# A change to a kernel

A Trainium2 kernel in Tile for eight cores. Each change is traced through the code before it is run; then its result is given, and at the end why.

## The inputs

From the reference program:

~~~python
D_MODEL = 1024
BATCH = 1
SEQ = 1024
DEPTH = 1
CONV_W = D_MODEL
CONV_K = 3
M_HEADS = 8
M_V = D_MODEL
M_DV = M_V // M_HEADS
M_DK = M_DV // 2
M_QK = M_HEADS * M_DK
QK_CONV_K = 4
CHUNK = 64
P_HEADS = 8
N_KEYS = 128
N_EXPERTS = N_KEYS * N_KEYS
P_TOPK = 16
P_DQ = 256
P_DKH = P_DQ // 2
P_BLOCK = 128
EPS = 1e-6
_IN_SIZES = (CONV_W, CONV_W, CONV_W, M_QK, M_QK, M_V, M_V, M_HEADS, M_HEADS, D_MODEL, D_MODEL)
IN_WIDTH = sum(_IN_SIZES)
SPLIT_IDX = tuple(int(s) for s in np.cumsum(_IN_SIZES)[:-1])
kernel_name = "hybrid_conv_mlstm_peer_block"
_drawn_inputs = setup_float32
def setup_float32(seed: int = 0) -> dict:
    key = jax.random.key(0)
    ks = jax.random.split(key, 24)
    L, D = DEPTH, D_MODEL
    def nrm(k, shape, scale):
        return jax.random.normal(k, shape, jnp.float32) * scale
    return {
        "x": nrm(ks[0], (BATCH, SEQ, D), 1.0),
        "c": nrm(ks[1], (BATCH, D), 1.0),
        "w_ada": nrm(ks[2], (L, D, 6 * D), 0.2 * D ** -0.5),
        "b_ada": nrm(ks[3], (L, 6 * D), 0.02),
        "norm1_pre": 1.0 + nrm(ks[4], (L, D), 0.05),
        "norm1_post": 1.0 + nrm(ks[5], (L, D), 0.05),
        "w_in": nrm(ks[6], (L, D, IN_WIDTH), D ** -0.5),
        "conv_a_w": nrm(ks[7], (L, CONV_K, CONV_W), CONV_K ** -0.5),
        "conv_qk_w": nrm(ks[8], (L, QK_CONV_K, 2 * M_QK), QK_CONV_K ** -0.5),
        "b_igate": nrm(ks[9], (L, M_HEADS), 0.1),
        "b_fgate": jnp.linspace(3.0, 6.0, M_HEADS, dtype=jnp.float32)[None, :] + nrm(ks[10], (L, M_HEADS), 0.1),
        "mh_norm_w": 1.0 + nrm(ks[11], (L, M_V), 0.05),
        "w_branch_a": nrm(ks[12], (L, CONV_W, D), CONV_W ** -0.5),
        "w_branch_m": nrm(ks[13], (L, M_V, D), M_V ** -0.5),
        "w_out": nrm(ks[14], (L, D, D), D ** -0.5),
        "norm2_pre": 1.0 + nrm(ks[15], (L, D), 0.05),
        "norm2_post": 1.0 + nrm(ks[16], (L, D), 0.05),
        "peer_wq": nrm(ks[17], (L, D, P_HEADS * P_DQ), D ** -0.5),
        "peer_subkeys": nrm(ks[18], (L, P_HEADS, 2, N_KEYS, P_DKH), P_DKH ** -0.5),
        "peer_u": nrm(ks[19], (L, N_EXPERTS, D), D ** -0.5),
        "peer_v": nrm(ks[20], (L, N_EXPERTS, D), D ** -0.5),
    }
def setup_float32(seed=0):
    import zlib
    import numpy as np
    out = dict(_drawn_inputs(seed))
    spreads = {}
    factors = {'norm1_pre': 3.208,
     'norm1_post': 4.194,
     'b_igate': 200.0,
     'mh_norm_w': 7.074,
     'norm2_post': 8.0}
    for name, (base, spread) in spreads.items():
        noise = np.random.default_rng([zlib.crc32(name.encode()), seed]).standard_normal(out[name].shape)
        drawn = base * np.exp(spread * noise) if base else spread * noise
        out[name] = __import__('jax').numpy.asarray(drawn.astype(out[name].dtype))
    for name, factor in factors.items():
        out[name] = (out[name] * factor).astype(out[name].dtype)
    return out
def setup_inputs():
    return {k: jnp.asarray(v).astype(jnp.bfloat16) for k, v in setup_float32(0).items()}
~~~

## The kernel

This version passes the check below. Parts that the changes do not touch are left out, as marked.

~~~python
import math
import concourse.bass as bass
import concourse.tile as tile
from concourse import mybir
from concourse.kernels.custom_comms.mesh import tile_mesh_allgather_device, tile_mesh_alltoall_device
AL = mybir.AluOpType
AF = mybir.ActivationFunctionType
F32 = mybir.dt.float32
F32R = mybir.dt.float32r
F16 = mybir.dt.float16
BF = mybir.dt.bfloat16
I32 = mybir.dt.int32
AX = mybir.AxisListType
RG = [list(range(8))]
KB = 1024
EPS = 1e-6
LN32 = math.log(32.0)
CORES = ("core_a", "core_b", "hbm")
def input_shard_spec():
    return {
        "peer_u": (None, CORES, None),
        "peer_v": (None, CORES, None),
        "w_ada": (None, CORES, None),
    }
def dbg(name, ap):
    pass
def kernel(tc, ins, outs):
    nc = tc.nc
    pid = nc.partition_id()
    V, S, G, PE = nc.vector, nc.scalar, nc.gpsimd, nc.tensor
    with tc.sbuf_pool(name="big", bufs=1) as big, tc.psum_pool(name="ps", bufs=4) as ps:
        uid = [0]
        def T(shape, dtype, off, name):
            return big.tile(shape, dtype, name=name, offset=int(off))
        def PB(tag, dtype=F32, width=None):
            uid[0] += 1
            return ps.tile([128, width or (2048 // mybir.dt.size(dtype))], dtype, name=f"ps{uid[0]}", tag=tag)
        HIT = [(T([128, 8, n, 128], F16, 2 * k0 * KB, f"HI{k0}"), k0) for k0, n in ((0, 2), (2, 2), (4, 4))]
        LOT = [(T([128, 8, 4, 128], F16, (16 + 2 * k0) * KB, f"LO{k0}"), k0) for k0 in (0, 4)]
        def kt_of(tiles, k):
            t_, k0 = [p for p in tiles if p[1] <= k][-1]
            return t_[:, :, k - k0, :]
        WADA = T([128, 16, 128], BF, 64 * KB, "WADA")
        WADB = T([128, 32, 128], BF, 56 * KB, "WADB")
        WA = T([128, 8, 1024], BF, 80 * KB, "WA")
        WM = T([128, 8, 1024], BF, 96 * KB, "WM")
        WO = T([128, 8, 1024], BF, 112 * KB, "WO")
        WIN = T([128, 8, 1040], BF, 128 * KB, "WIN")
        SMALL = 176.5 * KB
        cur = [SMALL]
        def A(shape, dtype, name):
            n = 1
            for s in shape[1:]:
                n *= s
            b = (n * mybir.dt.size(dtype) + 31) // 32 * 32
            t = T(shape, dtype, cur[0], name)
            cur[0] += b
            assert cur[0] <= 207.5 * KB, (name, cur[0] / KB)
            return t
        p1 = [144.5 * KB]
        def P1(shape, dtype, name):
            n = 1
            for s in shape[1:]:
                n *= s
            b = (n * mybir.dt.size(dtype) + 31) // 32 * 32
            t = T(shape, dtype, p1[0], name)
            p1[0] += b
            assert p1[0] <= SMALL, (name, p1[0] / KB)
            return t
# ... lines 70 to 76 left out
        XO = T([128, 1024], BF, 76 * KB, "XO")
        cb = A([128, 1], BF, "cb")
        WIF = A([128, 8, 16], BF, "WIF")
        gb = A([128, 2], BF, "gb")
        wada_r = ins["w_ada"][0].rearrange("p (j n) -> p j n", n=128)
        def ld(**kw):
            return tc.keep_in_program_order(nc.sync.dma_start(**kw))
        def queue_behind(ins_, other):
            tc.add_manual_dep(ins_.ins, other.ins.name,
                              mybir.DependencyInfo(mybir.DependencyClass.NoSync, mybir.DependencyReason.DATA),
                              reason="issue order")
        def lnexp():
            return tc.keep_in_program_order(S.preload_act_table_set("natural_log_exp_and_others"))
        ld(out=cb[:], in_=ins["c"][:, bass.ds(pid * 128, 128)].rearrange("o p -> p o"))
        ld(out=XO[:], in_=ins["x"][0][bass.ds(pid * 128, 128), :])
        ld(out=WADA[:], in_=wada_r[:, 0:16, :])
        ld(out=rows[56:64, :], in_=vec("norm1_pre", 128))
        ld(out=rows[8:56, :], in_=vec("b_ada", 128))
        wr = ins["w_in"][0].rearrange("(k p) n -> p k n", p=128)
        def win(dst, src, w):
            ld(out=WIN[:, :, dst : dst + w], in_=wr[:, :, bass.ds(src, w)])
        def after(dst, src):
            return V.tensor_copy(dst, src)
        win(0, pid * 64 + 3072, 64)
        win(64, pid * 64 + 3584, 64)
        wsq = lambda n: ins[n][0].rearrange("(k p) n -> p k n", p=128)
        identf = A([128, 128], F32, "identf")
        G.memset(identf[:], 1.0)
        G.affine_select(out=identf[:], in_=identf[:], pattern=[[-1, 128]], base=0, channel_multiplier=1,
                        compare_op=AL.is_equal, fill=0.0)
        onesf = A([128, 128], F32, "onesf")
        G.memset(onesf[:], 1.0)
        triuf = A([128, 128], F32, "triuf")
        triu_c = G.affine_select(out=triuf[:], in_=onesf[:], pattern=[[1, 128]], base=0, channel_multiplier=-1,
                        compare_op=AL.is_ge, fill=0.0)
        queue_behind(G.dma_start(out=rows2[91:95, 0:64], in_=ins["conv_qk_w"][0][:, bass.ds(pid * 64, 64)]), triu_c)
        queue_behind(G.dma_start(out=rows2[91:95, 64:128], in_=ins["conv_qk_w"][0][:, bass.ds(pid * 64 + 512, 64)]), triu_c)
        queue_behind(G.dma_start(out=rows2[88:91, :], in_=ins["conv_a_w"][0][:, bass.ds(pid * 128, 128)]), triu_c)
        queue_behind(G.dma_start(out=gb[:, 0:1], in_=ins["b_igate"][:, bass.ds(pid, 1)].to_broadcast([128, 1])), triu_c)
        queue_behind(G.dma_start(out=gb[:, 1:2], in_=ins["b_fgate"][:, bass.ds(pid, 1)].to_broadcast([128, 1])), triu_c)
        identb = A([128, 128], BF, "identb")
        cst_b = V.tensor_copy(identb[:], identf[:])
        identh = A([128, 128], F16, "identh")
        cst_h = V.tensor_copy(identh[:], identf[:])
        triuh = A([128, 128], F16, "triuh")
        V.tensor_copy(triuh[:], triuf[:])
        onesh = A([128, 128], F16, "onesh")
        V.memset(onesh[:], 1.0)
        onesr = A([128, 128], F32R, "onesr")
# ... lines 126 to 135 left out
        eps_c, leps_c, lhalf_c, one_c = (cst[:, j : j + 1] for j in range(4))
        S.preload_act_table_set("natural_log_exp_and_others")
        cc_ = A([128, 1], F32, "cc_")
        cpc = V.tensor_copy(cc_[:], cb[:])
        queue_behind(cpc, cst_b)
        queue_behind(cpc, cst_h)
        se = A([128, 1], F32, "se")
        se_exp = S.activation(out=se[:], in_=cc_[:], func=AF.Exp, scale=-1.0)
        V.tensor_scalar(out=se[:], in0=se[:], scalar1=1.0, scalar2=None, op0=AL.add)
        V.reciprocal(se[:], se[:])
        V.tensor_mul(out=se[:], in0=se[:], in1=cc_[:])
        sil = A([128, 2], F16, "sil")
        V.tensor_copy(sil[:, 0:1], se[:])
        V.tensor_tensor(out=sil[:, 1:2], in0=se[:], in1=sil[:, 0:1], op=AL.subtract)
        def ada_part(W, n, name, stream=None):
            pa = PB("a")
            for j in range(n):
                PE.matmul(pa[:, 2 * j : 2 * j + 2], lhsT=W[:, j, :], rhs=sil[:], start=True, stop=True)
            mine = A([128, n], F32, name + "m")
            red = V.tensor_reduce(out=mine[:], in_=pa[:, 0 : 2 * n].rearrange("p (j two) -> p j two", two=2), axis=AX.X, op=AL.add)
            every = A([128, 8, n], F32, name + "e")
            tile_mesh_allgather_device(tc, every[:], mine[:], "R p f -> S p R f", replica_groups=RG, stream=stream)
            out = A([128, n], F32, name)
            return (mine, red), out, lambda: V.tensor_reduce(out=out[:], in_=every[:].rearrange("p r n -> p n r"), axis=AX.X, op=AL.add)
        (ada1m, ada1_red), ada1, ada1_sum = ada_part(WADA, 16, "ada1")
        after(WIN[0:1, 0, 128:129], ada1m[0:1, 0:1])
        win(128, pid * 128 + 4096, 128)
        ld(out=WIF[:], in_=wr[:, :, 6144:6160])
        ada1_sum()
        sqj = T([128, 1024], BF, 78 * KB, "sqj")
        ssx = A([128, 1], F32, "ssx")
        rsx = A([128, 1], F32, "rsx")
        queue_behind(S.activation(out=sqj[:], in_=XO[:], func=AF.Square, accum_out=ssx[:]), se_exp)
        S.activation(out=rsx[:], in_=ssx[:], func=AF.Ln, scale=1.0 / 1024, bias=eps_c)
        S.activation(out=rsx[:], in_=rsx[:], func=AF.Exp, scale=-0.5)
        dg = A([128, 128], F32, "dg")
        dgi = V.tensor_scalar(out=dg[:], in0=identf[:], scalar1=rsx[:, 0:1], scalar2=None, op0=AL.mult)
        queue_behind(ada1_red, dgi)
        pr = PB("a")
        PE.matmul(pr[:, 0:128], lhsT=onesf[:], rhs=dg[:], start=True, stop=True)
        rst = A([128, 128], F32, "rst")
        S.copy(rst[:], pr[:, 0:128])
        pxo = PB("b", BF)
        for k in range(8):
            PE.transpose(pxo[:, k * 128 : (k + 1) * 128], XO[:, k * 128 : (k + 1) * 128], identb[:])
        xn = T([128, 8, 128], F32, 80 * KB, "xn")
        V.tensor_tensor(out=xn[:], in0=pxo[:].rearrange("p (a b) -> p a b", a=8), in1=rst[:].unsqueeze(1).to_broadcast([128, 8, 128]), op=AL.mult)
        xoT = A([128, 8, 128], BF, "xoT")
        pt = PB("a", BF)
# ... lines 185 to 194 left out
        tmpa = A([128, 8], F32, "tmpa")
        V.tensor_tensor(out=B1, in0=ada1[:, 0:8], in1=cols[:, 8:16], op=AL.add)
        V.tensor_tensor(out=tmpa[:], in0=ada1[:, 8:16], in1=cols[:, 16:24], op=AL.add)
        V.scalar_tensor_tensor(out=A1, in0=tmpa[:], scalar=1.0, in1=cols[:, 56:64], op0=AL.add, op1=AL.mult)
        h32 = T([128, 8, 128], F32, 84 * KB, "h32")
        HL = [T([128, n, 128], F16, (88 + k0 / 4) * KB, f"HL{k0}") for k0, n in ((0, 2), (2, 2), (4, 4))]
        hl = lambda k: HL[min(k // 2, 2)][:, k if k < 2 else k - 2 if k < 4 else k - 4, :]
        HL2 = [T([128, 4, 128], F16, (124 + j) * KB, f"HL2{j}") for j in range(2)]
        def affine(eng, out, k):
            if eng is S:
                S.activation(out=out, in_=xn[:, k, :], func=AF.Identity, scale=A1[:, k : k + 1], bias=B1[:, k : k + 1])
            else:
                return eng.tensor_scalar(out=out, in0=xn[:, k, :], scalar1=A1[:, k : k + 1], scalar2=B1[:, k : k + 1],
                                         op0=AL.mult, op1=AL.add)
        last_h32 = None
        for k in range(8):
            r_ = affine(S if k in (1, 3, 6) else V, hl(k), k)
        gate = after(WIN[0:1, 0, 272:273], HL[2][0:1, 0, 0:1])
        win(272, pid * 128 + 5120, 128)
        for k in range(8):
            r_ = affine(S if k in (2, 5, 7) else V, h32[:, k, :], k)
            if k not in (2, 5, 7):
                queue_behind(r_, gate)
                last_h32 = r_
        tc.keep_in_program_order(S.copy(xoT[:], pxo[:].rearrange("p (a b) -> p a b", a=8)))
        pidv = V.partition_id()
        for j in range(2):
            wif = V.tensor_copy(WIN[:, :, 256 + j : 257 + j], WIF[:, :, bass.ds(pidv + 8 * j, 1)])
            queue_behind(wif, last_h32)
        for src, k0 in zip(HL, (0, 2, 4)):
            n = 4 if k0 == 4 else 2
            V.tensor_tensor(out=HL2[k0 // 4][:, k0 % 4 : k0 % 4 + n, :], in0=h32[:, k0 : k0 + n, :], in1=src[:], op=AL.subtract)
        flat = lambda t: t[:].rearrange("p r k t -> p r (k t)")
        gath = [(flat(dst), src[:].rearrange("p k t -> p (k t)")) for src, (dst, _) in zip(HL + HL2, HIT + LOT)]
        with tc.collective(replica_groups=RG, shared_outs=[o for o, _ in gath], sems=5) as cc:
            incs = [cc.remote_dma_broadcast_einops(o, i_, remote_sem=cc.sems[n], repeat="R p f -> S p R f")
                    for n, (o, i_) in enumerate(gath)]
            for n, (o, _) in enumerate(gath):
                cc.wait_inc(cc.sems[n], incs[n], acquire=[o])
        def half(dst, name, n, src=None):
            for j in range(n):
                w = 8 // n
                if src is not None:
                    after(dst[0:1, j * w, 0:1], src)
                ld(out=dst[:, j * w : (j + 1) * w, :], in_=wsq(name)[:, j * w : (j + 1) * w, :])
        after(WIN[0:1, 0, 656:657], HL2[1][0:1, 0, 0:1])
        for dst, src in ((656, pid * 128), (784, pid * 128 + 2048), (912, pid * 128 + 1024)):
            win(dst, src, 128)
        HF = T([128, 8, 8, 128], F32R, 80 * KB, "HF")
        WF = T([128, 3, 8, 128], F32R, 112 * KB, "WF")
        def proj(col, w, fine, tag, hook=None):
            res = [PB(tag), PB(tag)]
            for k in range(8) if fine is None else (0, 1, 4, 5, 2, 6, 3, 7):
                for hh in range(2):
                    r_ = slice(4 * hh, 4 * hh + 4)
                    if fine is None:
                        l_, m_ = WIN[:, k, col : col + w], kt_of(HIT, k)[:, r_, :]
                    else:
                        l_, m_ = WF[:, fine, k, :], HF[:, r_, k, :]
                    mm = PE.matmul(res[hh][0:w, :], lhsT=l_, rhs=m_, start=(k == 0), stop=(k == 7))
                    if fine == 0:
                        queue_behind(mm, ab_mm)
                if hook is not None and k == 1:
                    hook()
            return res
        off_uq = p1[0]
        uq = P1([128, 1040], F16, "uq")
        V.memset(uq[:, 0:3], 0.0)
        vt = P1([128, 8, 128], F16, "vt")
        ifs = A([128, 8, 2], F32, "ifs")
        pqk = [PB("a") for _ in range(2)]
        pv = [PB("b") for _ in range(4)]
        for ks in ((0, 1), (2, 3), (4, 5, 6, 7)):
            for k in ks:
                for hh in range(2):
                    tc.keep_in_program_order(PE.matmul(pqk[hh][:], lhsT=WIN[:, k, 0:128], rhs=kt_of(HIT, k)[:, 4 * hh : 4 * hh + 4, :],
                                                       start=(k == 0), stop=(k == 7)))
            for g in range(4):
                for j in range(2):
                    for k in ks:
                        tc.keep_in_program_order(PE.matmul(pv[g][:, j * 130 : j * 130 + 130], lhsT=kt_of(HIT, k)[:, g * 2 + j, :],
                                                           rhs=WIN[:, k, 128:258], start=(k == 0 and j == 0),
                                                           stop=(k == 7 and j == 1)))
            if ks[0] == 2:
                pt2 = PB("a", BF)
                PE.transpose(pt2[:, 0:128], rows2[:], identb[:])
                cols2 = A([128, 96], F32, "cols2")
                cols2_c = V.tensor_copy(cols2[:], pt2[:, 0:96])
        dq = [T([128, 128], BF, 46 * KB + 256 * j, f"dq{j}") for j in range(4)]
        for j in range(4):
            G.tensor_tensor(out=dq[j][:], in0=identf[:], in1=cols2[:, 91 + j : 92 + j].to_broadcast([128, 128]), op=AL.mult)
        w64 = A([128, 3], F32, "w64")
        G.tensor_scalar(out=w64[:], in0=cols2[:, 88:91], scalar1=1.0 / 64, scalar2=None, op0=AL.mult)
        dw = [T([128, 128], F32R, 47 * KB + 512 * j, f"dw{j}") for j in range(3)]
        for j in range(3):
            G.tensor_tensor(out=dw[j][:], in0=identf[:], in1=w64[:, j : j + 1].to_broadcast([128, 128]), op=AL.mult)
        for hh in range(2):
            S.copy(uq[:, 3 + hh * 512 : 3 + (hh + 1) * 512], pqk[hh][:])
        for g in range(4):
            pvv = pv[g][:, 0:260].rearrange("p (j c) -> p j c", j=2)
            S.copy(vt[:, 2 * g : 2 * g + 2, :], pvv[:, :, 0:128])
            V.tensor_copy(ifs[:, 2 * g : 2 * g + 2, :], pvv[:, :, 128:130])
        gbf = A([128, 2], F32, "gbf")
        queue_behind(V.tensor_copy(gbf[:], gb[:]), cols2_c)
        gt = A([128, 8, 8], F32, "gt")
        ip, fp, t0, t1, lf, lx, acl = (gt[:, j, :] for j in range(7))
        V.tensor_copy(ip, ifs[:, :, 0])
        V.tensor_copy(fp, ifs[:, :, 1])
        V.tensor_scalar(out=ip, in0=ip, scalar1=gbf[:, 0:1], scalar2=None, op0=AL.add)
        V.tensor_scalar(out=fp, in0=fp, scalar1=gbf[:, 1:2], scalar2=None, op0=AL.add)
        S.activation(out=t0, in_=fp, func=AF.Abs)
        S.activation(out=t0, in_=t0, func=AF.Exp, scale=-1.0)
        gate_ln = S.activation(out=t0, in_=t0, func=AF.Ln, bias=one_c)
        V.tensor_scalar(out=t1, in0=fp, scalar1=0.0, scalar2=None, op0=AL.min)
        V.tensor_tensor(out=lf, in0=t1, in1=t0, op=AL.subtract)
        V.tensor_tensor_scan(out=lx, data0=lf, data1=lf, initial=0.0, op0=AL.add, op1=AL.bypass)
        tho = P1([128, 1024], F16, "tho")
        dbg("lf", lf)
        V.tensor_tensor(out=lx, in0=lx, in1=lf, op=AL.subtract)
        po_ = [PB("a"), PB("a")]
        def o_mm(ks):
            for k in ks:
                for hh in range(2):
                    tc.keep_in_program_order(PE.matmul(po_[hh][:], lhsT=WIN[:, k, 272:400], rhs=kt_of(HIT, k)[:, 4 * hh : 4 * hh + 4, :],
                                                       start=(k == 0), stop=(k == 7)))
        o_mm(range(5))
        pB = PB("a")
        tc.keep_in_program_order(PE.matmul(pB[:, 0:8], lhsT=triuf[:], rhs=lf, start=True, stop=False))
        tc.keep_in_program_order(PE.matmul(pB[:, 0:8], lhsT=onesf[:], rhs=lx, start=False, stop=True))
        o_mm(range(5, 8))
        for hh in range(2):
            queue_behind(S.activation(out=tho[:, hh * 512 : (hh + 1) * 512], in_=po_[hh][:], func=AF.Tanh, scale=0.5), gate_ln)
        AB = A([128, 16], F32, "AB")
        ac = AB[:, 0:8]
        V.tensor_copy(AB[:, 8:16], pB[:, 0:8])
        V.tensor_tensor(out=ac, in0=ip, in1=pB[:, 0:8], op=AL.subtract)
        acl_i = V.tensor_scalar(out=acl, in0=ac, scalar1=-LN32, scalar2=None, op0=AL.add)
        MR = P1([128, 1024], F32, "MR")
        mR = P1([128, 1024], F32, "mR")
        pAB = PB("a")
        ab_mm = tc.keep_in_program_order(PE.matmul(pAB[0:16, 0:128], lhsT=AB[:], rhs=identf[:], start=True, stop=True))
        ABr = A([16, 128], F32, "ABr")
        abr_i = V.tensor_copy(ABr[:], pAB[0:16, 0:128])
        queue_behind(abr_i, acl_i)
        wfc = queue_behind(S.copy(WF[:, 0, :, :], WIN[:, :, 656:784]), gate_ln)
        queue_behind(S.copy(WF[:, 1, :, :], WIN[:, :, 784:912]), gate_ln)
        for k in range(8):
            hf_i = (G if k < 4 else V).tensor_tensor(out=HF[:, :, k, :], in0=kt_of(HIT, k), in1=kt_of(LOT, k), op=AL.add)
            if k >= 4:
                queue_behind(hf_i, abr_i)
        queue_behind(V.tensor_copy(WF[:, 2, :, :], WIN[:, :, 912:1040]), hf_i)
        ABd = tc.dram_tile([16, 128], F32, name="ABd")
        ld(out=ABd, in_=ABr[:])
        for j, dst in enumerate((MR, mR)):
            ld(out=dst[:], in_=ABd[8 * j : 8 * j + 8, :].rearrange("(o a) b -> o (a b)", o=1).to_broadcast([128, 1024]))
        ld(out=WADB[:], in_=wada_r[:, 16:48, :])
        ld(out=rows3[0:8, :], in_=vec("norm1_post", 128))
        ld(out=rows3[8:16, :], in_=vec("norm2_pre", 128))
        ld(out=rows3[16:24, :], in_=vec("norm2_post", 128))
        ld(out=rows3[24:25, :], in_=ins["mh_norm_w"][:, bass.ds(pid * 128, 128)])
        for dst, src in ((400, pid * 128 + 7184), (528, pid * 128 + 6160)):
            win(dst, src, 128)
        scan_i = V.tensor_tensor_scan(out=MR[:], data0=MR[:], data1=zc[:].to_broadcast([128, 1024]), initial=0.0, op0=AL.max, op1=AL.max)
        queue_behind(scan_i, hf_i)
        dbg("MR", MR[:])
        qkc = P1([128, 1024], F16, "qk_")
        kt = P1([64, 1024], F16, "k_")
        qk = [qkc[0:64, :], kt[:]]
        th = P1([128, 512], F16, "th")
        for hh in range(2):
            pc = PB("b")
            for j in range(4):
                tc.keep_in_program_order(PE.matmul(pc[:], lhsT=dq[j][:], rhs=uq[:, hh * 512 + j : hh * 512 + j + 512], start=(j == 0), stop=(j == 3)))
            S.activation(out=th[:], in_=pc[:], func=AF.Tanh, scale=0.5)
            queue_behind(V.scalar_tensor_tensor(out=qkc[:, hh * 512 : (hh + 1) * 512], in0=th[:], scalar=1.0, in1=pc[:], op0=AL.add, op1=AL.mult), hf_i)
        ld(out=kt[:], in_=qkc[64:128, :])
        UN = [T([128, 4, 1024], BF, (64 + 8 * (j % 2)) * KB, f"UN{j}") for j in range(4)]
        ur = ins["peer_u"][0].rearrange("(b p) d -> p b d", p=128)
        for j in range(2):
            ld(out=UN[j][:], in_=ur[:, 4 * j : 4 * j + 4, :])
        half(WA, "w_branch_a", 2)
        half(WM, "w_branch_m", 2)
        half(WO, "w_out", 2)
        pass
        pass
        Wt = P1([128, 36 * 128], F16, "Wt")
        md = P1([128, 128], F32, "md")
        WO_ = [i * 8 * 128 - 128 * (i * (i - 1) // 2) for i in range(8)]
        for i in range(8):
            b, o = i * 128, WO_[i]
            V.tensor_scalar(out=md[:], in0=MR[:, b : b + 128], scalar1=ac[:, i : i + 1], scalar2=None, op0=AL.max)
            S.activation(out=Wt[:, o : o + 128], in_=md[:], func=AF.Exp, scale=-1.0, bias=acl[:, i : i + 1])
            if i < 7:
                S.activation(out=Wt[:, o + 128 : o + 1024 - b], in_=MR[:, b + 128 :], func=AF.Exp, scale=-1.0, bias=acl[:, i : i + 1])
            last_wt = V.tensor_tensor(out=Wt[:, o : o + 128], in0=Wt[:, o : o + 128], in1=triuh[:], op=AL.mult)
        queue_behind(V.tensor_tensor(out=mR[:], in0=mR[:], in1=MR[:], op=AL.add), last_wt)
        for hh in range(2):
            sl = slice(hh * 512, (hh + 1) * 512)
            S.activation(out=mR[:, sl], in_=mR[:, sl], func=AF.Exp, scale=-2.0, bias=leps_c)
        pt3_ = PB("a", BF)
        PE.transpose(pt3_[:, 0:128], rows3[:], identb[:])
        cols3 = A([128, 25], F32, "cols3")
        V.tensor_copy(cols3[:], pt3_[:, 0:25])
        _, ada2, ada2_sum = ada_part(WADB, 32, "ada2", "o")
        c32 = T([128, 1024], F32, 32 * KB, "c32")
        up = T([128, 1032], F32R, 36 * KB, "up")
        cv = T([128, 1024], F32, 41 * KB, "cv")
        off_ya = cur[0]
        YA = A([128, 8, 128], F16, "YA")
        V.tensor_copy(up[:, 0:2], zc[:].to_broadcast([128, 2]))
        for hh, pp in enumerate(proj(656, 128, 0, "b")):
            S.copy(c32[:, hh * 512 : (hh + 1) * 512], pp[:])
        for hh, pp in enumerate(proj(784, 128, 1, "b")):
            V.tensor_tensor(out=up[:, 2 + hh * 512 : 2 + (hh + 1) * 512], in0=pp[:], in1=c32[:, hh * 512 : (hh + 1) * 512],
                            op=AL.mult)
        pbb = proj(912, 128, 2, "b")
        for hh in range(2):
            pcv = PB("a")
            for j in range(3):
                PE.matmul(pcv[:], lhsT=dw[j][:], rhs=up[:, hh * 512 + j : hh * 512 + j + 512], start=(j == 0), stop=(j == 2))
            S.copy(cv[:, hh * 512 : (hh + 1) * 512], pcv[:])
        num, den = [], []
        Pt = [T([128, 512], F16, off_uq + j * KB, f"Pt{j}") for j in range(2)] + [P1([128, 512], F16, f"Pt{j}") for j in range(2, 4)]
        n_ = 0
        for hh in range(2):
            num.append(PB("b"))
            den.append(PB("b"))
            for i in range(4 * hh + 4):
                P = Pt[n_ % 4]
                n_ += 1
                b = i * 128
                lo = max(b, hh * 512)
                w = (hh + 1) * 512 - lo
                o = lo - hh * 512
                wo = WO_[i] + lo - b
                psc = PB("a")
                PE.matmul(psc[:, 0:w], lhsT=qk[1][:, b : b + 128], rhs=qk[0][:, lo : lo + w], start=True, stop=True)
                V.tensor_tensor(out=P[:, 0:w], in0=psc[:, 0:w], in1=Wt[:, wo : wo + w], op=AL.mult)
                st, sp = i == 0, i == 4 * hh + 3
                PE.matmul(num[hh][:, o:512], lhsT=vt[:, i, :], rhs=P[:, 0:w], start=st, stop=sp)
                PE.matmul(den[hh][:, o:512], lhsT=onesh[:], rhs=P[:, 0:w], start=st, stop=sp)
            if hh == 0:
                for h2_, pp in enumerate(pbb):
                    V.tensor_tensor(out=YA[:, 4 * h2_ : 4 * h2_ + 4, :], in0=pp[:].rearrange("p (s t) -> p s t", s=4),
                                    in1=cv[:, h2_ * 512 : (h2_ + 1) * 512].rearrange("p (s t) -> p s t", s=4), op=AL.mult)
                YAR = A([128, 8, 128], F16, "YAR")
                tile_mesh_alltoall_device(tc, YAR[:], YA[:], replica_groups=RG)
        nt = [T([128, 512], F32, (16 + 2 * j) * KB, f"nt{j}") for j in range(2)]
        lse = lnexp()
        off_ym = cur[0]
        YM = A([128, 8, 128], F16, "YM")
        last_ym = None
        def norm(hh):
            nonlocal last_ym
            sl = slice(hh * 512, (hh + 1) * 512)
            sq = T([128, 512], F32R, 20 * KB, f"sq{hh}")
            e1 = T([128, 512], F32, 22 * KB, f"e1{hh}")
            fl = T([128, 512], F32, (24 + 2 * hh) * KB, f"fl{hh}")
            S.activation(out=sq[:], in_=num[hh][:], func=AF.Square, scale=128.0 ** -0.5)
            S.activation(out=e1[:], in_=den[hh][:], func=AF.Square, scale=EPS ** 0.5)
            pq = PB("a")
            tc.keep_in_program_order(PE.matmul(pq[:], lhsT=onesr[:], rhs=sq[:], start=True, stop=True))
            V.scalar_tensor_tensor(out=fl[:], in0=mR[:, sl], scalar=1e19, in1=e1[:], op0=AL.min, op1=AL.max)
            V.scalar_tensor_tensor(out=fl[:], in0=pq[:], scalar=1e-18, in1=fl[:], op0=AL.add, op1=AL.add)
            queue_behind(S.activation(out=fl[:], in_=fl[:], func=AF.Ln), lse)
            S.activation(out=fl[:], in_=fl[:], func=AF.Exp, scale=-0.5)
            V.tensor_tensor(out=nt[hh][:], in0=num[hh][:], in1=fl[:], op=AL.mult)
            V.scalar_tensor_tensor(out=nt[hh][:], in0=tho[:, sl], scalar=1.0, in1=nt[hh][:], op0=AL.add, op1=AL.mult)
            last_ym = V.tensor_scalar(out=YM[:, 4 * hh : 4 * hh + 4, :], in0=nt[hh][:].rearrange("p (s t) -> p s t", s=4),
                            scalar1=cols3[:, 24:25], scalar2=0.5, op0=AL.mult, op1=AL.mult)
        norm(0)
        res_ga = proj(528, 128, None, "a", lambda: norm(1))
        YMR = A([128, 8, 128], F16, "YMR")
        tile_mesh_alltoall_device(tc, YMR[:], YM[:], replica_groups=RG)
        adb = A([128, 4, 8], F32, "adb")
        queue_behind(ada2_sum(), last_ym)
        V.tensor_tensor(out=adb[:].rearrange("p j r -> p (j r)"), in0=ada2[:], in1=cols[:, 24:56], op=AL.add)
        V.tensor_tensor(out=G1, in0=adb[:, 0, :], in1=cols3[:, 0:8], op=AL.mult)
        V.tensor_copy(B2, adb[:, 1, :])
        V.scalar_tensor_tensor(out=A2, in0=adb[:, 2, :], scalar=1.0, in1=cols3[:, 8:16], op0=AL.add, op1=AL.mult)
        V.tensor_tensor(out=G2, in0=adb[:, 3, :], in1=cols3[:, 16:24], op=AL.mult)
        YG = T([128, 8, 2, 128], F16, 28 * KB, "YG")
        YGR = A([128, 8, 2, 128], F16, "YGR")
        for kind, col in ((0, 528), (1, 400)):
            for hh, pp in enumerate(proj(col, 128, None, "a") if kind else res_ga):
                S.activation(out=YG[:, 4 * hh : 4 * hh + 4, kind, :], in_=pp[:].rearrange("p (s t) -> p s t", s=4),
                             func=AF.Tanh, scale=0.5)
        tile_mesh_alltoall_device(tc, YGR[:].rearrange("p s c t -> p s (c t)"), YG[:].rearrange("p s c t -> p s (c t)"),
                                  replica_groups=RG)
        U = T([128, 8, 2048], BF, 32 * KB, "U")
        def u_part(j, behind=None):
            for blk in range(4 * j, 4 * j + 4):
                pu = PB("b" if j == 3 else "a", BF)
                for k in range(8):
                    t_ = PE.transpose(pu[:, k * 128 : (k + 1) * 128], UN[j][:, blk % 4, k * 128 : (k + 1) * 128], identb[:])
                    if behind is not None and k == 0:
                        queue_behind(t_, behind)
                on_act = blk in (8, 9, 10, 12) if behind is not None else blk % 2
                eng = S.copy if on_act else V.tensor_copy
                cp = eng(U[:, :, blk * 128 : (blk + 1) * 128], pu[:].rearrange("p (k e) -> p k e", k=8))
                if behind is not None:
                    queue_behind(cp, last_rs if on_act else last_h2)
        SKN = T([128, 16, 128], BF, 160 * KB, "SKN")
        ld(out=SKN[:], in_=ins["peer_subkeys"][0].rearrange("h c n d -> n (h c) d"))
        for j in range(2):
            u_part(j)
            ld(out=UN[j + 2][:], in_=ur[:, 4 * j + 8 : 4 * j + 12, :])
        WQ = T([128, 8, 2048], BF, 0, "WQ")
        half(WQ, "peer_wq", 4, YGR[0:1, 0, 0, 0:1])
        q4 = 128 * KB
        MH = T([128, 8, 128], F16, q4, "MH")
        mt = [T([128, 512], F32, q4 + 4 * KB + 2 * KB * j, f"mt{j}") for j in range(4)]
        pAs, pMs = [PB("b") for _ in range(2)], [PB("b") for _ in range(2)]
        for pps, Wt_, src in ((pAs, WA, YAR), (pMs, WM, YMR)):
            for cc in range(8):
                for k in range(8):
                    PE.matmul(pps[cc // 4][:, (cc % 4) * 128 : (cc % 4 + 1) * 128], lhsT=Wt_[:, k, cc * 128 : (cc + 1) * 128],
                              rhs=src[:, k, :], start=(k == 0), stop=(k == 7))
        r4 = lambda t: t[:].rearrange("p (s t) -> p s t", s=4)
        for hh in range(2):
            sl = slice(4 * hh, 4 * hh + 4)
            V.scalar_tensor_tensor(out=r4(mt[hh]), in0=YGR[:, sl, 0, :], scalar=1.0, in1=r4(pAs[hh]), op0=AL.add, op1=AL.mult)
        for hh in range(2):
            sl = slice(4 * hh, 4 * hh + 4)
            tc.keep_in_program_order(V.scalar_tensor_tensor(out=r4(mt[2 + hh]), in0=YGR[:, sl, 1, :], scalar=1.0, in1=r4(pMs[hh]), op0=AL.add, op1=AL.mult))
            tc.keep_in_program_order(V.scalar_tensor_tensor(out=MH[:, sl, :], in0=r4(mt[hh]), scalar=64.0, in1=r4(mt[2 + hh]), op0=AL.mult, op1=AL.add))
        py = [PB("a") for _ in range(2)]
        for kh in range(2):
# ... lines 523 to 530 left out
        h2 = T([128, 8, 128], F32, q4 + 24 * KB, "h2")
        H2 = T([128, 8, 128], F16, q4 + 28 * KB, "H2")
        x1T = A([128, 8, 128], F32, "x1T")
        HS = [slice(4 * hh, 4 * hh + 4) for hh in range(2)]
        v4_ = lambda t: t[:].rearrange("p (s t) -> p s t", s=4)
        gb4 = lambda g, sl: g[:, sl].unsqueeze(2).to_broadcast([128, 4, 128])
        rb4 = lambda: rst[:].unsqueeze(1).to_broadcast([128, 4, 128])
        lnexp()
        def rms(sq, scale, bias):
            pss = PB("b")
            for k in range(8):
                PE.matmul(pss[:, 0:128], lhsT=onesb[:], rhs=sq[:, k, :], start=(k == 0), stop=(k == 7))
            tc.keep_in_program_order(S.activation(out=rst[:], in_=pss[:, 0:128], func=AF.Ln, scale=scale, bias=eps_c))
            return tc.keep_in_program_order(S.activation(out=rst[:], in_=rst[:], func=AF.Exp, scale=-0.5, bias=bias))
        for hh in range(2):
            S.activation(out=sqy[:, HS[hh], :], in_=v4_(py[hh]), func=AF.Square)
        for hh in range(2):
            V.tensor_tensor(out=yw[:, HS[hh], :], in0=v4_(py[hh]), in1=gb4(G1, HS[hh]), op=AL.mult)
        first_rs = rms(sqy, 0.25 / 1024, lhalf_c)
        for sl in HS:
            tc.keep_in_program_order(V.tensor_tensor(out=yw[:, sl, :], in0=yw[:, sl, :], in1=rb4(), op=AL.mult))
            last_x1 = tc.keep_in_program_order(V.tensor_tensor(out=x1T[:, sl, :], in0=yw[:, sl, :], in1=xoT[:, sl, :], op=AL.add))
            S.activation(out=sqz[:, sl, :], in_=x1T[:, sl, :], func=AF.Square)
        for sl in HS:
            queue_behind(V.tensor_tensor(out=yw[:, sl, :], in0=x1T[:, sl, :], in1=gb4(A2, sl), op=AL.mult), last_x1)
        last_rs = rms(sqz, 1.0 / 1024, zc[:])
        for sl in HS:
            V.tensor_tensor(out=h2[:, sl, :], in0=yw[:, sl, :], in1=rb4(), op=AL.mult)
            last_h2 = V.tensor_tensor(out=H2[:, sl, :], in0=h2[:, sl, :], in1=gb4(B2, sl), op=AL.add)
        skT = T([128, 16, 128], BF, 172 * KB, "skT")
        for g in range(2):
            pk = PB("a", BF)
            for j in range(8):
                t_ = PE.transpose(pk[:, j * 128 : (j + 1) * 128], SKN[:, g * 8 + j, :], identb[:])
                if j == 0:
                    queue_behind(t_, last_wo)
            queue_behind(S.copy(skT[:, g * 8 : g * 8 + 8, :], pk[:].rearrange("p (a b) -> p a b", a=8)), (first_rs, last_rs)[g])
        for j in range(2, 4):
            u_part(j, last_wo)
        HA = T([128, 8, 8, 128], F16, 64 * KB, "HA")
        tile_mesh_allgather_device(tc, HA[:].rearrange("p r k t -> p r (k t)"), H2[:].rearrange("p k t -> p (k t)"),
                                   "R p f -> S p R f", replica_groups=RG)
        VV = T([128, 16, 1024], BF, 80 * KB, "VV")
        vr = ins["peer_v"][0].rearrange("(b p) d -> p b d", p=128)
        for j in range(4):
            after(VV[0:1, 4 * j, 0:1], HA[0:1, 0, 0, 0:1])
            ld(out=VV[:, 4 * j : 4 * j + 4, :], in_=vr[:, 4 * j : 4 * j + 4, :])
        qh = T([128, 2, 16, 128], F16, 120 * KB, "qh")
        sc = T([128, 16, 128], I32, 112 * KB, "sc")
        iot = A([128, 128], I32, "iot")
        G.iota(iot[:], pattern=[[1, 128]], base=0, channel_multiplier=0)
        def queries(g):
            pq = PB("a")
            for j in range(4):
                m = g * 4 + j
                for k in range(8):
                    PE.matmul(pq[:, j * 128 : (j + 1) * 128], lhsT=WQ[:, k, m * 128 : (m + 1) * 128], rhs=H2[:, k, :],
                              start=(k == 0), stop=(k == 7))
            r4 = pq[:].rearrange("p (s t) -> p s t", s=4)
            S.copy(qh[:, 0, 4 * g : 4 * g + 4, :], r4)
            V.tensor_tensor(out=qh[:, 1, 4 * g : 4 * g + 4, :], in0=r4, in1=qh[:, 0, 4 * g : 4 * g + 4, :], op=AL.subtract)
        def scores(g):
            pS = PB("a")
            for j in range(4):
                m = g * 4 + j
                for s_ in range(2):
                    PE.matmul(pS[:, j * 128 : (j + 1) * 128], lhsT=qh[:, s_, m, :], rhs=skT[:, m, :], start=(s_ == 0),
                              stop=(s_ == 1))
            V.scalar_tensor_tensor(out=sc[:, 4 * g : 4 * g + 4, :], in0=pS[:].bitcast(I32).rearrange("p (a b) -> p a b", a=4),
                                   scalar=-128, in1=iot[:].unsqueeze(1).to_broadcast([128, 4, 128]), op0=AL.bitwise_and,
                                   op1=AL.bitwise_or)
        queries(0)
# ... lines 603 to 608 left out
        def K(shape, dtype, name):
            n = 1
            for s in shape[1:]:
                n *= s
            t = T(shape, dtype, tk[0], name)
            tk[0] += (n * mybir.dt.size(dtype) + 31) // 32 * 32
            assert tk[0] <= 32 * KB, name
            return t
        NEG = -3.0e38
# ... lines 618 to 625 left out
        code = K([128, 50], I32, "code")
        pos = 0
        for a0, a1, nb in ((0, 1, 16), (1, 2, 8), (2, 3, 5), (3, 4, 4), (4, 5, 3), (5, 8, 2), (8, 16, 1)):
            na = a1 - a0
            o = cand[:, :, pos : pos + na * nb].rearrange("p h (a b) -> p h a b", a=na)
            V.tensor_tensor(out=o, in0=v4[:, :, 0, a0:a1].unsqueeze(3).to_broadcast([128, 8, na, nb]),
                            in1=v4[:, :, 1, 0:nb].unsqueeze(2).to_broadcast([128, 8, na, nb]), op=AL.add)
            G.iota(code[:, pos : pos + na * nb].rearrange("p (a b) -> p a b", a=na), pattern=[[16, na], [1, nb]], base=16 * a0,
# ... lines 634 to 636 left out
        V.scalar_tensor_tensor(out=ci, in0=ci, scalar=-256, in1=code[:].unsqueeze(1).to_broadcast([128, 8, 50]),
                               op0=AL.bitwise_and, op1=AL.bitwise_or)
# ... lines 639 to 645 left out
        V.tensor_tensor(out=ge[:], in0=s16[:], in1=s16[:, :, 0:1].to_broadcast([128, 8, 16]), op=AL.subtract)
        S.activation(out=ge[:], in_=ge[:], func=AF.Exp)
        gs = K([128, 8], F32, "gs")
        V.tensor_reduce(out=gs[:], in_=ge[:], axis=AX.X, op=AL.add)
        V.reciprocal(gs[:], gs[:])
        EG = K([128, 3, 128], BF, "EG")
        V.tensor_tensor(out=EG[:, 2, :].rearrange("p (h k) -> p h k", h=8), in0=ge[:],
                        in1=gs[:].unsqueeze(2).to_broadcast([128, 8, 16]), op=AL.mult)
        rk = K([128, 2, 8, 16], I32, "rk")
        si = s16[:].bitcast(I32)
        V.tensor_scalar(out=rk[:, 0, :, :], in0=si, scalar1=0xF0, scalar2=4, op0=AL.bitwise_and, op1=AL.arith_shift_right)
        V.tensor_scalar(out=rk[:, 1, :, :], in0=si, scalar1=0xF, scalar2=None, op0=AL.bitwise_and)
# ... lines 658 to 660 left out
        V.tensor_scalar(out=ki[:], in0=v16[:].bitcast(I32), scalar1=127, scalar2=None, op0=AL.bitwise_and)
# ... lines 662 to 677 left out
        EGT = A([128, 3, 128], BF, "EGT")
        V.tensor_copy(EGT[:], pt3[:, 0:384].rearrange("p (a b) -> p a b", a=3))
        GZ = T([128, 16, 4, 8, 32], BF, 128 * KB, "GZ")
        GS = [T([128, 8, 16, 32], BF, (16 + 8 * j) * KB, f"GS{j}") for j in range(2)]
        GR = [T([128, 8, 16, 32], BF, 8 * (j % 2) * KB, f"GR{j}") for j in range(4)]
        OA = T([128, 128, 64], BF, 112 * KB, "OA")
        OB = T([128, 128, 64], BF, 160 * KB, "OB")
        def zphase(half):
            for blk in range(16):
                pz = PB("b")
                for k in range(8):
                    rhs = HA[:, :, k, half * 64 : half * 64 + 64].rearrange("p r (c t) -> p c r t", c=2)
                    PE.matmul(pz[:], lhsT=U[:, k, blk * 128 : (blk + 1) * 128], rhs=rhs, start=(k == 0), stop=(k == 7))
                S.activation(out=GZ[:, blk, 2 * half : 2 * half + 2, :, :].rearrange("p c r t -> p (c r t)"), in_=pz[:],
                             func=AF.Gelu_apprx_tanh)
        tab = T([128, 16, 64], BF, off_ym, "tab")
        EJ = T([128, 2, 8, 64], BF, off_ya, "EJ")
# ... lines 695 to 697 left out
        def gates(half):
            E = EGT[:, :, half * 64 : half * 64 + 64]
# ... lines 700 to 723 left out
        def gmul(half):
            for c2 in range(2):
                ch = half * 2 + c2
                g_ = GZ[:, :, ch, :, :]
                V.tensor_tensor(out=g_, in0=g_, in1=GR[ch][:].rearrange("p r n t -> p n r t"), op=AL.mult)
        fin = {}
        def vphase(t0, t1, j):
            nt_ = t1 - t0
            YS = T([128, 8, 8, nt_], BF, (32 + 8 * (j % 2)) * KB, f"YS{j}")
            YR = T([128, 8, 8, nt_], BF, (48 + 8 * (j % 2)) * KB, f"YR{j}")
# ... lines 734 to 746 left out
        def finish(t0, t1, j):
# ... lines 748 to 752 left out
            YR = fin[j]
# ... lines 754 to 786 left out
            OT = T([np_, 8, dj * 128], BF, (64 + 8 * (j % 2)) * KB, f"OT{j}")
# ... lines 788 to 800 left out
~~~

## The check

Each version is built for the chip and then run in the instruction-level simulator with its race detector on. The run must end, and the outputs must be finite and agree with the reference within bounds. A version can fail by a data race, a semaphore race, a deadlock, NaN or inf, wrong values, a read of memory that it has not written, or a refusal by the build. The simulator fills memory that was never written with NaN and refuses most reads of bytes that still belong to an earlier tile. Tile gives a tile its slot at its first write; tiles of one tag take their slots in the order in which the code first writes them, while other ready work may be reordered; a deadlock over slots is found when the kernel is built.

## Change 1, to the kernel above

~~~diff
--- before.py
+++ after.py
@@ -238,7 +238,7 @@
                     after(dst[0:1, j * w, 0:1], src)
                 ld(out=dst[:, j * w : (j + 1) * w, :], in_=wsq(name)[:, j * w : (j + 1) * w, :])
         after(WIN[0:1, 0, 656:657], HL2[1][0:1, 0, 0:1])
-        for dst, src in ((656, pid * 128), (784, pid * 128 + 2048), (912, pid * 128 + 1024)):
+        for dst, src in ((656, pid * 128), (784, pid * 128 + 2048)):
             win(dst, src, 128)
         HF = T([128, 8, 8, 128], F32R, 80 * KB, "HF")
         WF = T([128, 3, 8, 128], F32R, 112 * KB, "WF")
@@ -287,7 +287,7 @@
         G.tensor_scalar(out=w64[:], in0=cols2[:, 88:91], scalar1=1.0 / 64, scalar2=None, op0=AL.mult)
         dw = [T([128, 128], F32R, 47 * KB + 512 * j, f"dw{j}") for j in range(3)]
         for j in range(3):
-            G.tensor_tensor(out=dw[j][:], in0=identf[:], in1=w64[:, j : j + 1].to_broadcast([128, 128]), op=AL.mult)
+            dw_i = G.tensor_tensor(out=dw[j][:], in0=identf[:], in1=w64[:, j : j + 1].to_broadcast([128, 128]), op=AL.mult)
         for hh in range(2):
             S.copy(uq[:, 3 + hh * 512 : 3 + (hh + 1) * 512], pqk[hh][:])
         for g in range(4):
@@ -305,6 +305,8 @@
         S.activation(out=t0, in_=fp, func=AF.Abs)
         S.activation(out=t0, in_=t0, func=AF.Exp, scale=-1.0)
         gate_ln = S.activation(out=t0, in_=t0, func=AF.Ln, bias=one_c)
+        tc.keep_in_program_order(gate_ln)
+        exp_set = tc.keep_in_program_order(S.preload_act_table_set("exp_and_others"))
         V.tensor_scalar(out=t1, in0=fp, scalar1=0.0, scalar2=None, op0=AL.min)
         V.tensor_tensor(out=lf, in0=t1, in1=t0, op=AL.subtract)
         V.tensor_tensor_scan(out=lx, data0=lf, data1=lf, initial=0.0, op0=AL.add, op1=AL.bypass)
@@ -322,8 +324,6 @@
         tc.keep_in_program_order(PE.matmul(pB[:, 0:8], lhsT=triuf[:], rhs=lf, start=True, stop=False))
         tc.keep_in_program_order(PE.matmul(pB[:, 0:8], lhsT=onesf[:], rhs=lx, start=False, stop=True))
         o_mm(range(5, 8))
-        for hh in range(2):
-            queue_behind(S.activation(out=tho[:, hh * 512 : (hh + 1) * 512], in_=po_[hh][:], func=AF.Tanh, scale=0.5), gate_ln)
         AB = A([128, 16], F32, "AB")
         ac = AB[:, 0:8]
         V.tensor_copy(AB[:, 8:16], pB[:, 0:8])
@@ -336,15 +336,17 @@
         ABr = A([16, 128], F32, "ABr")
         abr_i = V.tensor_copy(ABr[:], pAB[0:16, 0:128])
         queue_behind(abr_i, acl_i)
-        wfc = queue_behind(S.copy(WF[:, 0, :, :], WIN[:, :, 656:784]), gate_ln)
-        queue_behind(S.copy(WF[:, 1, :, :], WIN[:, :, 784:912]), gate_ln)
-        for k in range(8):
+        tc.keep_in_program_order(S.copy(WF[:, 0, :, :], WIN[:, :, 656:784]))
+        for hh in range(2):
+            tho_i = tc.keep_in_program_order(S.activation(out=tho[:, hh * 512 : (hh + 1) * 512], in_=po_[hh][:], func=AF.Tanh, scale=0.5))
+        wfx = S.copy(WF[:, 1, :, :], WIN[:, :, 784:912])
+        for k in (0, 1, 4, 5, 2, 6, 3, 7):
             hf_i = (G if k < 4 else V).tensor_tensor(out=HF[:, :, k, :], in0=kt_of(HIT, k), in1=kt_of(LOT, k), op=AL.add)
-            if k >= 4:
-                queue_behind(hf_i, abr_i)
+            queue_behind(hf_i, dw_i if k < 4 else acl_i if k == 4 else abr_i)
         queue_behind(V.tensor_copy(WF[:, 2, :, :], WIN[:, :, 912:1040]), hf_i)
         ABd = tc.dram_tile([16, 128], F32, name="ABd")
         ld(out=ABd, in_=ABr[:])
+        win(912, pid * 128 + 1024, 128)
         for j, dst in enumerate((MR, mR)):
             ld(out=dst[:], in_=ABd[8 * j : 8 * j + 8, :].rearrange("(o a) b -> o (a b)", o=1).to_broadcast([128, 1024]))
         ld(out=WADB[:], in_=wada_r[:, 16:48, :])
@@ -357,17 +359,19 @@
         scan_i = V.tensor_tensor_scan(out=MR[:], data0=MR[:], data1=zc[:].to_broadcast([128, 1024]), initial=0.0, op0=AL.max, op1=AL.max)
         queue_behind(scan_i, hf_i)
         dbg("MR", MR[:])
-        qkc = P1([128, 1024], F16, "qk_")
+        qkc = P1([64, 1024], F16, "qk_")
         kt = P1([64, 1024], F16, "k_")
         qk = [qkc[0:64, :], kt[:]]
-        th = P1([128, 512], F16, "th")
-        for hh in range(2):
+        th = P1([128, 1024], F16, "th")
+        for hh in range(2):
+            sl = slice(hh * 512, (hh + 1) * 512)
             pc = PB("b")
             for j in range(4):
                 tc.keep_in_program_order(PE.matmul(pc[:], lhsT=dq[j][:], rhs=uq[:, hh * 512 + j : hh * 512 + j + 512], start=(j == 0), stop=(j == 3)))
-            S.activation(out=th[:], in_=pc[:], func=AF.Tanh, scale=0.5)
-            queue_behind(V.scalar_tensor_tensor(out=qkc[:, hh * 512 : (hh + 1) * 512], in0=th[:], scalar=1.0, in1=pc[:], op0=AL.add, op1=AL.mult), hf_i)
-        ld(out=kt[:], in_=qkc[64:128, :])
+            tc.keep_in_program_order(S.activation(out=th[:, sl], in_=pc[:], func=AF.Tanh, scale=0.5))
+            for dst, p in ((qkc, 0), (kt, 64)):
+                qk_i = V.scalar_tensor_tensor(out=dst[0:64, sl], in0=th[p : p + 64, sl], scalar=1.0, in1=pc[p : p + 64, :], op0=AL.add, op1=AL.mult)
+                queue_behind(qk_i, hf_i)
         UN = [T([128, 4, 1024], BF, (64 + 8 * (j % 2)) * KB, f"UN{j}") for j in range(4)]
         ur = ins["peer_u"][0].rearrange("(b p) d -> p b d", p=128)
         for j in range(2):
@@ -403,7 +407,7 @@
         YA = A([128, 8, 128], F16, "YA")
         V.tensor_copy(up[:, 0:2], zc[:].to_broadcast([128, 2]))
         for hh, pp in enumerate(proj(656, 128, 0, "b")):
-            S.copy(c32[:, hh * 512 : (hh + 1) * 512], pp[:])
+            tc.keep_in_program_order(S.copy(c32[:, hh * 512 : (hh + 1) * 512], pp[:]))
         for hh, pp in enumerate(proj(784, 128, 1, "b")):
             V.tensor_tensor(out=up[:, 2 + hh * 512 : 2 + (hh + 1) * 512], in0=pp[:], in1=c32[:, hh * 512 : (hh + 1) * 512],
                             op=AL.mult)
@@ -438,6 +442,7 @@
                     V.tensor_tensor(out=YA[:, 4 * h2_ : 4 * h2_ + 4, :], in0=pp[:].rearrange("p (s t) -> p s t", s=4),
                                     in1=cv[:, h2_ * 512 : (h2_ + 1) * 512].rearrange("p (s t) -> p s t", s=4), op=AL.mult)
                 YAR = A([128, 8, 128], F16, "YAR")
+                after(YAR[0:1, 0, 0:1], HF[0:1, 0, 7, 0:1])
                 tile_mesh_alltoall_device(tc, YAR[:], YA[:], replica_groups=RG)
         nt = [T([128, 512], F32, (16 + 2 * j) * KB, f"nt{j}") for j in range(2)]
         lse = lnexp()
~~~

### Trace

1. The diff, hunk by hunk.
- (a) The early loop no longer loads WIN columns 912:1040.
- (b) `dw_i` names the last GpSimd product into `dw`.
- (c) `gate_ln` joins the program-order chain, and an `exp_and_others` table preload follows it.
- (d) The two `tho` Tanhs leave their old place.
- (e) They return after the copy into `WF[:, 0]`. The HF loop runs k = 0,1,4,5,2,6,3,7 with new queue edges, and `win(912, ...)` now follows `ld(out=ABd, ...)`.
- (f) `qkc` shrinks to 64 partitions and `th` grows to 1024 columns. `kt` is written by VectorE from partitions 64:128, and its DMA goes.
- (g) The `c32` copies are chained.
- (h) A VectorE copy from HF into one element of YAR is added.

2. Hunks (a) and (e): who writes WIN[:, :, 912:1040] before its first read? The reader is `queue_behind(V.tensor_copy(WF[:, 2, :, :], WIN[:, :, 912:1040]), hf_i)`. In the new text it is followed by `ABd = tc.dram_tile(...)`, then `ld(out=ABd, in_=ABr[:])`, and only then `win(912, pid * 128 + 1024, 128)`. The load is therefore traced after the copy.

3. Could another line fill those columns earlier? The printed `win` calls before the copy have dst 0, 64 (width 64 each), 128, 272, 656 and 784 (width 128 each). The last ends at column 911. The `wif` copies write columns 256 and 257. The `after` lines write single elements at columns 128, 272 and 656. The loads at 400 and 528 come later and end at 655. Lines 70 to 76 and 126 to 135 are left out, but the old code filled this range with exactly the removed load. No printed line writes columns 912 to 1039 before the copy.

4. Could Tile move the load ahead of the copy? Dependencies are taken from the order in which accesses are traced. With the read first and the write second, the pair is write-after-read: the DMA must wait for the copy. The `queue_behind` edge only places the copy after the k = 7 sum, and the `ld` chain orders sync DMAs among themselves. Neither supplies the data. On every schedule the copy reads 8 runs of 128 bf16 values per partition that nothing has written. WIN spans 128 KB to 144.25 KB, and the tiles later placed at `q4` = 128 KB come far below. The bytes are uninitialised, which the simulator holds as NaN.

5. Where would it go if the read were let through? `proj(912, 128, 2, "b")` uses `WF[:, 2, k, :]` as lhsT, so `pbb` would be NaN, then YA by `in0=pp[:]`, then YAR on all cores. The offending access itself is the read in the `WF[:, 2]` copy, before any of these.

6. Hunks (c) to (e), PSUM: does the later `tho` starve tag "a"? The first writes run pqk0, pqk1, pt2, po0, po1, pB, pAB. With four slots, po1 can take pqk0's slot, pB pqk1's and pAB pt2's, so pAB need not wait for the po_ tiles. The next "a" tile, `pt3_`, needs a free slot of the tag, and po0's is released by its Tanh. That Tanh waits on `o_mm(range(5, 8))` and on the ScalarE copy of WIN columns 656:784, which are still loaded early. No cycle appears there. The Trainium skill's page "ScalarE: Activation LUTs" lists exp and tanh together in `exp_and_others`, so the named set serves the Tanhs.

7. Hunk (e), edges: does the new k order leave `hf_i` misleading? The list ends with 3 (GpSimd) and 7 (VectorE), so the final `hf_i` is a VectorE instruction, and the later VectorE edges on `hf_i` stay on one engine. The k < 4 sums sit behind `dw_i` on GpSimd. k = 4 sits behind `acl_i`, and 5, 6 and 7 behind `abr_i`. All those targets are traced earlier, so the edges point backwards and close no loop. GpSimd reads and writes only SBUF here.

8. Hunk (f), operands: `th[64:128]` is the one SBUF tensor input, `pc[64:128]` the one PSUM input, and both are fp16 or fp32 reads. The PSUM page allows VectorE one PSUM tensor input, and there is one. The output starts at partition 0 while the inputs start at 64; the hang model on the VectorE page concerns two SBUF tensor inputs in different quadrants, which this is not. Each half writes its own columns of `th`, `qkc` and `kt` before the score matmuls read them.

9. Hunk (f), space in P1, in bytes: uq 2080, vt 2048, tho 2048, MR 4096, mR 4096, qk 2048, k 2048, th 2048, Wt 9216, md 512 and two Pt of 1024 sum to 32288. The region from 144.5 KB to 176.5 KB is 32768 bytes, which leaves 480. Whether lines 70 to 76 also call P1 is not visible, so the printed sum fits but the full total is open.

10. Hunks (g) and (h): the chained copies need proj results that depend on HF, WF and `ab_mm`, none of which waits on a later ScalarE chain member. The YAR copy reads HF k = 7, written by VectorE long before. WA at 80 KB overlaps HF, so this further reader delays WA's load until the copy ends. The copy waits on no WA data, so no wait closes on itself. The all-to-all then overwrites the one YAR element after the copy, as an ordered write.

11. Weighing: the certain fault is the copy into `WF[:, 2]` of WIN columns whose load is now traced after it. It occurs on every schedule, ahead of its NaN consequences in `pbb` and YA. The unseen P1 total is only a possibility. The forecast is a failure by a read of memory never written, with NaN on the way as the nearest alternative label.

Verdict before the run: it reads memory that it has not written, or goes out of bounds (chance of passing: 4 in 100).

### Result

The version read memory that it had not written, or went out of bounds.

~~~text
concourse.bass_interp.WorkerFailure: Worker process crashed during simulation: 4 (exit code 1), 8 (exit code 1)
Worker 4 raised RuntimeError: Attempt to read data for sbuf tensor WIN_117 (id: 16) accessed memory that's uninitialized
(The other workers' errors are in this exception's `raised`, and on stderr.)
~~~

## Trying a fix

Steps 2 to 4 already found this fault: worker 4's uninitialised `WIN_117` is `WIN`, and columns 912:1040 are read for `WF[:, 2]` before the moved `win(912, ...)`. The copy must be traced after that load; moving the copy preserves the new load order.

~~~diff
--- before.py
+++ after.py
@@ -344,8 +344,8 @@
             hf_i = (G if k < 4 else V).tensor_tensor(out=HF[:, :, k, :], in0=kt_of(HIT, k), in1=kt_of(LOT, k), op=AL.add)
             queue_behind(hf_i, dw_i if k < 4 else acl_i if k == 4 else abr_i)
-        queue_behind(V.tensor_copy(WF[:, 2, :, :], WIN[:, :, 912:1040]), hf_i)
         ABd = tc.dram_tile([16, 128], F32, name="ABd")
         ld(out=ABd, in_=ABr[:])
         win(912, pid * 128 + 1024, 128)
+        queue_behind(V.tensor_copy(WF[:, 2, :, :], WIN[:, :, 912:1040]), hf_i)
         for j, dst in enumerate((MR, mR)):
             ld(out=dst[:], in_=ABd[8 * j : 8 * j + 8, :].rearrange("(o a) b -> o (a b)", o=1).to_broadcast([128, 1024]))
~~~

The copy now follows the load as a read after a write, so it waits for the data, and `proj(912, ...)` still follows the copy. The load waits behind the `ABd` store, which needs only `ABr` and never this copy, so no cycle is added. No space total changes, and the failing version had already passed the build. The remaining risk is a fault behind the first, in the split `qkc` and `kt` writes or the ScalarE chain. Chance of passing: 90 in 100.

The patched version passed the check.

The pass confirms the cause: with only the copy moved, no uninitialised read remains. The patch cures it and keeps the new load order. Loading above the copy's old place, and so above `ABd`, would also serve but give that order up. "which needs only `ABr`" is too narrow: the `ld` chain also holds the store behind earlier loads. No other hunk was tested alone, and the patched version was not run on a chip.

## Why change 1 failed

The deciding rule, that the first write must be traced before the read, comes from the code and Tile's dependency tracking. Before the change, the early loop traced this load ahead of the copy.

A chip would be harmed: the copy would take whatever SBUF held, and `proj(912, 128, 2, "b")` would multiply it into `pbb` and YA.

The trace in hindsight. The forecast was right, and the deciding steps 2 to 4 hold.

Step 6 leaves out the earlier tag "a" tiles, such as `pa`, `pr` and `pt`, which use the same four slots. They do not change its pairing: po1 is still the fourth first write after pqk0, so it can take pqk0's slot.

Step 9's sum recounts to 32288, with 480 spare; whether lines 70 to 76 add to it rested on left-out code. The patched version builds with the same P1 tiles, which settles that the region holds them, whatever those lines add. Its pass also bears out, in the simulator, what steps 6, 7, 8 and 10 concluded about the other hunks.

To carry over. When a load is moved later in a Tile kernel, check that every read that needs the loaded columns, by a copy or by any other instruction, is still traced after it, because a read traced first makes the pair a write-after-read and never waits for the data.
